# A change to a kernel

A Trainium2 kernel in raw Bass. Each change is traced through the code before it is run; then its result is given, and at the end why.

## The inputs

From the reference program:

~~~python
D_MODEL = 1024
BATCH = 1
SEQ = 128
DEPTH = 1
DEC_BATCH = 1
DEC_SEQ = 512
PAST_LEN = 128
GRID_W = 64
SSD_EXPAND = 2
SSD_D_INNER = SSD_EXPAND * D_MODEL
SSD_HEADDIM = 64
SSD_HEADS = SSD_D_INNER // SSD_HEADDIM
SSD_GROUPS = 8
D_STATE = 128
CONV_W = 5
CHUNK = 128
XBC_DIM = SSD_D_INNER + 2 * SSD_GROUPS * D_STATE
N_HEADS = 16
N_KV_HEADS = 4
HEAD_DIM = D_MODEL // N_HEADS
Q_BLOCK = 128
ROPE_THETA = 10000.0
N_KEYS = 128
N_EXPERTS = N_KEYS * N_KEYS
PEER_HEADS = 8
PEER_TOPK = 16
PEER_DQ = 256
TOK_BLOCK = 128
EPS = 1e-6
IN_SIZES = (SSD_D_INNER, XBC_DIM, SSD_HEADS, SSD_HEADS, N_HEADS * HEAD_DIM,
            N_KV_HEADS * HEAD_DIM, N_KV_HEADS * HEAD_DIM, D_MODEL, D_MODEL)
IN_DIM = SSD_D_INNER + XBC_DIM + 2 * SSD_HEADS + N_HEADS * HEAD_DIM + 2 * N_KV_HEADS * HEAD_DIM + 2 * D_MODEL
kernel_name = "hybrid_ssd_gqa_peer_diffusion_step"
~~~

The reference program's inputs, by name, type and shape:

~~~text
x_prompt: float32 [1, 128, 1024]
x_sample: float32 [1, 512, 1024]
cache_k: float32 [1, 1, 128, 4, 64]
cache_v: float32 [1, 1, 128, 4, 64]
state_ssm_fwd: float32 [1, 1, 32, 64, 128]
state_ssm_bwd: float32 [1, 1, 32, 64, 128]
c: float32 [1, 1024]
c_ctx: float32 [1024]
w_ada: float32 [1, 1024, 6144]
b_ada: float32 [1, 6144]
norm1_w: float32 [1, 1024]
norm2_w: float32 [1, 1024]
w_in: float32 [1, 1024, 9792]
conv_w: float32 [1, 5, 4096]
conv_b: float32 [1, 4096]
a_log_f: float32 [1, 32]
a_log_b: float32 [1, 32]
dt_bias_f: float32 [1, 32]
dt_bias_b: float32 [1, 32]
d_skip: float32 [1, 32]
ssd_norm_w: float32 [1, 2048]
w_ssd_out: float32 [1, 2048, 1024]
q_norm_w: float32 [1, 64]
k_norm_w: float32 [1, 64]
w_attn_out: float32 [1, 1024, 1024]
w_o: float32 [1, 1024, 1024]
w_pq: float32 [1, 1024, 2048]
peer_keys: float32 [1, 8, 2, 128, 128]
peer_u: float32 [1, 16384, 1024]
peer_v: float32 [1, 16384, 1024]
final_norm_w: float32 [1024]
~~~

## The kernel

This version passes the check below. Parts that the changes do not touch are left out, as marked.

~~~python
from contextlib import ExitStack
import concourse.bass as bass
from concourse import mybir
F32 = mybir.dt.float32
F32R = mybir.dt.float32r
U32 = mybir.dt.uint32
BF16 = mybir.dt.bfloat16
ALU = mybir.AluOpType
ACT = mybir.ActivationFunctionType
AX = mybir.AxisListType
P = 128
D = 1024
KD = D // P
T = 640
NT = T // P
TH = T // 2
EPS = 1e-6
# ... lines 18 to 25 left out
NTS = 2
TS = NTS * P
# ... lines 28 to 38 left out
N_SO = 8
# ... lines 40 to 51 left out
U_SO = U_ZG + N_ZG
U_O = U_SO + N_SO
# ... lines 54 to 58 left out
def group(t):
    return 0 if t == 0 else 1
class Stream:
    def __init__(self, nc, K):
        self.nc, self.K = nc, K
    def load(self, sp, n, slot):
        K = self.K
# ... lines 66 to 70 left out
        K = self.K
# ... lines 72 to 75 left out
    def lo(self, dve, n, slot):
        K = self.K
        dve.wait_ge(K.w_hi_done, n + 1)
        self.nc.vector.tensor_tensor(K.wlo[slot][:, :], K.raw[slot][:, :], K.whi[slot][:, :].bitcast(F32),
                                     ALU.subtract).then_inc(K.w_lo_done, 1)
# ... lines 81 to 87 left out
def phase_modulate(nc, K, ctx):
    S = Stream(nc, K)
    sem = K.phase_semaphores(ctx)
    sb = lambda n, s, d=F32: ctx.enter_context(nc.sbuf_tensor(n, s, d))
# ... lines 92 to 110 left out
    ps_x = [[quarters(K.bank[b]) for b in pair] for pair in ((0, 1), (2, 3), (4, 7))]
# ... lines 112 to 115 left out
    sq_done = sem("m_sq"); ms_done = sem("m_ms"); rt_done = sem("m_rt"); rstd_done = sem("m_rstd")
    xn_done = sem("m_xn"); xT_done = sem("m_xT"); xT_ev = sem("m_xT_ev"); dt_mm = sem("m_dt_mm"); dt_ev = sem("m_dt_ev"); hf_done = sem("m_hf"); hhi_done = sem("m_hhi"); hlo_done = sem("m_hlo")
# ... lines 118 to 153 left out
    def _(act):
# ... lines 155 to 160 left out
        for t in range(NT):
            if t:
                act.wait_ge(sq_done, t)
            nc.scalar.activation(sq, xt[:, t, :], ACT.Square, accum_out=ssq[:, t:t + 1]).then_inc(sq_done, 1)
        act.wait_ge(ms_done, 1)
        nc.scalar.activation(rstd[:, :], ssq[:, :], ACT.Sqrt).then_inc(rt_done, 1)
        for t in range(NT):
            for h in range(2):
                act.wait_ge(xT_done, 2 * t + h + 1)
                nc.scalar.activation(xT[:, 4 * h:4 * h + 4, t * P:(t + 1) * P], ps_x[t % 3][h][:, :, :], ACT.Copy).then_inc(xT_ev, 1)
# ... lines 171 to 178 left out
        for kd in range(KD):
            for g, cols in ((group(0), slice(0, P)), (group(1), slice(P, T))):
                nc.scalar.activation(xT[:, kd, cols], xT[:, kd, cols], ACT.Identity, scale=K.mul1[:, kd, g:g + 1],
                                     bias=K.add1[:, kd, g:g + 1]).then_inc(hf_done, 1)
# ... lines 183 to 188 left out
    def _(dve):
        K.enter(dve)
        def split(kd):
            dve.wait_ge(hf_done, 2 * kd + 2)
            nc.vector.tensor_copy(K.hT[0][:, kd, :], xT[:, kd, :]).then_inc(hhi_done, 1)
            dve.wait_ge(hhi_done, kd + 1)
            nc.vector.tensor_tensor(K.hT[1][:, kd, :], xT[:, kd, :], K.hT[0][:, kd, :].bitcast(F32), ALU.subtract).then_inc(hlo_done, 1)
        nc.vector.memset(ps_row[:, :], 0.0).then_inc(row_zero, 1)
        dve.wait_ge(sq_done, NT)
        nc.vector.tensor_scalar(ssq[:, :], ssq[:, :], 1.0 / D, EPS, ALU.mult, ALU.add).then_inc(ms_done, 1)
        dve.wait_ge(rt_done, 1)
        nc.vector.reciprocal(rstd[:, :], rstd[:, :]).then_inc(rstd_done, 1)
        dve.wait_ge(rstd_done, 1)
        for t in range(NT):
            nc.vector.tensor_scalar(xt[:, t, :], xt[:, t, :], rstd[:, t:t + 1], None, ALU.mult).then_inc(xn_done, 1)
# ... lines 204 to 217 left out
        nc.vector.tensor_tensor(dtwl[:, :], dtw[:, :], dtwh[:, :].bitcast(F32), ALU.subtract).then_inc(dtw_lo, 1)
        S.lo(dve, 0, 0)
        for kd in range(KD):
# ... lines 221 to 223 left out
    K.x_turned, K.ada_taken, K.steps_split, K.steps_moved, K.lows_done = xT_done, ada_used, dtw_lo, dt_ev, hlo_done
    K.steps_mm, K.masks_made = dt_mm, iota_done
    @block.tensor
    def _(pe):
        K.enter(pe)
        pe.sem_inc(K.hilo_free, 2)
        def transposes(t):
            pe.wait_ge(xn_done, t + 1)
            for h in range(2):
                if t >= 3:
                    pe.wait_ge(xT_ev, 2 * (t - 3) + h + 1)
                for k in range(4):
                    kd = 4 * h + k
# ... lines 237 to 261 left out
        for kd in range(KD):
            pe.wait_ge(hlo_done, kd + 1)
# ... lines 264 to 273 left out
def phase_tokens(nc, K, ctx):
    S = Stream(nc, K)
    sem = K.phase_semaphores(ctx)
    sb = lambda n, s, d=F32: ctx.enter_context(nc.sbuf_tensor(n, s, d))
    PAIRS = N_TOK // 2
    QH, KH = 8, NKV
    PARTS = (3, 4, 2, 5)
# ... lines 281 to 286 left out
    bias = sb("dt_bias", [P, 64]); nega = sb("nega", [P, 64])
# ... lines 288 to 295 left out
    ss = [sb(f"q_ss{i}", [P, QH]) for i in range(2)]
# ... lines 297 to 302 left out
    mm_done = sem("t_mm"); sq_done = sem("t_sq"); ms_done = sem("t_ms"); rt_done = sem("t_rt"); x_read = sem("t_x_read")
    v_done = sem("t_v"); src_done = sem("t_src"); ck_done = sem("t_ck"); k0_done = sem("t_k0"); tr_done = sem("t_tr"); tr_ev = sem("t_tr_ev")
# ... lines 305 to 325 left out
    def _(sp):
# ... lines 327 to 339 left out
        sp.dma_start(bias[:, 0:32], bc(K.dt_bias_f)).then_inc(par_in, 16)
        sp.dma_start(bias[:, 32:64], bc(K.dt_bias_b)).then_inc(par_in, 16)
# ... lines 342 to 351 left out
        for j in range(4):
            for i, part in enumerate((2, 5)):
                sp.dma_start(b_row[32 * j:32 * j + 2, i * UC:(i + 1) * UC],
                             K.b_ada[:, part * D + j * UC:part * D + (j + 1) * UC].partition_broadcast(2).rearrange("a o d -> a (o d)")).then_inc(brow_in, 16)
# ... lines 356 to 369 left out
        for j in range(4):
            for i in range(2):
                sp.dma_start(K.gates[0:2, i * D + j * UC:i * D + (j + 1) * UC], b_row[32 * j:32 * j + 2, i * UC:(i + 1) * UC]).then_inc(g_out, 16)
# ... lines 373 to 378 left out
    def _(pool):
# ... lines 380 to 383 left out
        for n, w in enumerate((wq, wk)):
            for f in range(2):
                part = w[:, :].rearrange("p (a f d) -> p a f d", a=2, f=2)[:, :, f, :].unsqueeze(1).to_broadcast([P, 4, 2, 16])
# ... lines 387 to 392 left out
    def _(act):
        K.enter(act)
        def square(i, t):
            act.wait_ge(mm_done, NT * i + t + 1)
            n = (QH if i < 2 else KH) * HD
            nc.scalar.activation(sq[t % 2][:, 0:n], ps[t][:, 0:n], ACT.Square).then_inc(sq_done, 1)
            if i == 2:
                nc.scalar.activation(K.vals[:, t, :], ps[t][:, n:2 * UC], ACT.Copy).then_inc(v_done, 1)
        def root(i, t):
            c = NT * i + t
            act.wait_ge(ms_done, c + 1)
            n = QH if i < 2 else KH
            nc.scalar.activation(ss[c % 2][:, 0:n], ss[c % 2][:, 0:n], ACT.Sqrt).then_inc(rt_done, 1)
        def evacuate(g):
            n = turn[g]
            act.wait_ge(tr_done, n + 1)
# ... lines 409 to 418 left out
        nc.scalar.activation(ex[:, :, :], ax[:, :, :], ACT.Exp, scale=-1.0).then_inc(ex_done, 1)
# ... lines 420 to 454 left out
    def _(dve):
# ... lines 456 to 462 left out
        def normed(i, t):
# ... lines 464 to 467 left out
            dve.wait_ge(sq_done, c + 1)
            link(nc.vector.tensor_reduce(s, heads(sq[t % 2][:, 0:n * HD]), axis=AX.X, op=ALU.add))
            nc.vector.tensor_scalar(s, s, 1.0 / HD, EPS, ALU.mult, ALU.add).then_inc(ms_done, 1)
            dve.wait_ge(rt_done, c + 1)
# ... lines 472 to 477 left out
            if turn[g] >= 3 and g >= 4:
                dve.wait_ge(tr_done, turn[g - 3] + 1)
            kd = o[:, :].rearrange("p (h c d) -> p h c d", h=KH, c=2)
            if t == 0:
# ... lines 482 to 484 left out
                else:
# ... lines 486 to 488 left out
                    nc.vector.tensor_copy(kd[:, :, 1, :], heads(kn0[:, :])).then_inc(src_done, 1)
# ... lines 490 to 504 left out
            if i == 2:
                nc.vector.tensor_copy(kd[:, :, 1, :], kd[:, :, 0, :]).then_inc(src_done, 1)
# ... lines 507 to 535 left out
        for i in range(PAIRS):
# ... lines 537 to 541 left out
            if i == 0:
                dve.wait_ge(small, 32)
                dve.wait_ge(tr_done, turn[COLS] + 1)
# ... lines 545 to 550 left out
                nc.vector.tensor_copy(K.add2[:, :, :], modc[:, 0:8, :]).then_inc(scale_done, 1)
                nc.vector.tensor_scalar(K.mul2[:, :, :], modc[:, 8:16, :], 1.0, None, ALU.add).then_inc(scale_done, 1)
                dve.wait_ge(scale_done, 2)
                for g in range(2):
                    nc.vector.tensor_tensor(K.mul2[:, :, g], K.mul2[:, :, g], n2[:, :], ALU.mult).then_inc(scale_done, 1)
# ... lines 556 to 562 left out
    def _(pe):
# ... lines 564 to 572 left out
        def transposes(g):
# ... lines 574 to 588 left out
            mm.then_inc(tr_done, 1)
# ... lines 590 to 646 left out
def phase_attention(nc, K, ctx):
    S = Stream(nc, K)
    sem = K.phase_semaphores(ctx)
    sb = lambda n, s, d=F32: ctx.enter_context(nc.sbuf_tensor(n, s, d))
    SCALE = float(HD) ** -0.5
    STEPS = [(hp, qt) for hp in range(NH // 2) for qt in range(1, NT)]
    PARTS = [(hp, half) for hp in range(NH // 2) for half in range(2)]
# ... lines 654 to 702 left out
    def _(pe):
# ... lines 704 to 730 left out
        def pv(i):
            hp, half = PARTS[i]
            kv = slice((hp // 2) * HD, (hp // 2 + 1) * HD)
            rows = [slice(64 * e, 64 * e + 64) for e in range(2)]
            pe.wait_ge(ptev, 2 * (4 * hp + 2 * half + 2))
# ... lines 736 to 743 left out
        def piece(p):
            m, half = p // 2, p % 2
# ... lines 746 to 776 left out
    def _(dve):
# ... lines 778 to 788 left out
        def normalise(j, e):
            dve.wait_ge(exp_done, 2 * j + e + 1)
            n = 2 if first(j) else 1
            nc.vector.reciprocal(rc[:, j, e, 0:n], sm[:, j, e, 0:n]).then_inc(rc_done, 1)
# ... lines 793 to 797 left out
        def output(i):
            hp, half = PARTS[i]
            dve.wait_ge(pv_done, i + 1)
            if half == 0:
                nc.vector.tensor_copy(K.QT[:, hp, 0:P], ps_o[:, 2 * P:3 * P])
            at = P + 2 * P * half
# ... lines 804 to 817 left out
        for j in range(J + 2):
# ... lines 819 to 828 left out
            if j == 1:
                S.lo(dve, U_SSD + 1, 1)
            if j in LO_AT and j < J:
                S.lo(dve, U_SSD + LO_AT[j] + 2, LO_AT[j] % 2)
# ... lines 833 to 838 left out
        K.last_output = lambda dve: output(len(PARTS) - 1)
        K.last_convolution = last_convolution
        K.leave(dve)
    @block.scalar
    def _(act):
        K.enter(act)
        act.wait_ge(zero, 1)
        def exponentials(j, e):
# ... lines 847 to 849 left out
            ins = nc.scalar.activation(prob[j % 2][:, e, :], scores[:, e, :], ACT.Exp, bias=nb[:, j, e, 0:1], scale=SCALE,
                                       accum_out=sm[:, j, e, 0:1])
            if first(j):
                ins = nc.scalar.activation(prob0[:, e, :], scores0[:, e, :], ACT.Exp, bias=nb[:, j, e, 1:2], scale=SCALE,
                                           accum_out=sm[:, j, e, 1:2])
# ... lines 855 to 891 left out
        K.last_silu = lambda act: silu(GROUPS - 1)
        K.leave(act)
    K.last_store, K.xc_out = (lambda sp: store_xc(sp, GROUPS - 1)), xc_out
    K.all_sums, K.outputs_copied = pv_done, oev
def phase_attn_out(nc, K, ctx):
    S = Stream(nc, K)
    sem = K.phase_semaphores(ctx)
    sb = lambda n, s, d=F32: ctx.enter_context(nc.sbuf_tensor(n, s, d))
# ... lines 900 to 923 left out
    def _(pe):
        K.enter(pe)
        for i in range(N_AT):
# ... lines 927 to 931 left out
            for m in range(2):
                for k in range(KD):
                    if i == 0 and m == 0 and k % 2 == 0:
                        pe.wait_ge(ol_done, k // 2 + 1)
                    cols = slice(m * P, (m + 1) * P)
# ... lines 937 to 963 left out
    def _(dve):
        K.enter(dve)
        for q in range(4):
# ... lines 967 to 969 left out
            nc.vector.tensor_tensor(oT[1][:, 2 * q:2 * q + 2, :], K.QT[:, 2 * q:2 * q + 2, :],
                                    oT[0][:, 2 * q:2 * q + 2, :].bitcast(F32), ALU.subtract).then_inc(ol_done, 1)
        S.lo(dve, U_AT + 1, 1)
        K.last_convolution(dve)
        for i in range(N_AT - 1):
            S.lo(dve, U_AT + i + 2, i % 2)
        K.leave(dve)
    K.yb_evicted, K.yb_out = ev_done, out_done
def phase_ssd(nc, K, ctx):
    S = Stream(nc, K)
    sem = K.phase_semaphores(ctx)
    sb = lambda n, s, d=F32: ctx.enter_context(nc.sbuf_tensor(n, s, d))
# ... lines 982 to 1015 left out
    z_mm, z_copied, z_silu, gz_done, sq_done = sem("s_zmm"), sem("s_zcp"), sem("s_zsilu"), sem("s_gz"), sem("s_sq_done")
# ... lines 1017 to 1100 left out
    def _(pool):
# ... lines 1102 to 1105 left out
        def build_rT(b):
# ... lines 1107 to 1110 left out
            for r, part in ((0, dAh[:, c, at:at + HPG].bitcast(F32)), (1, K.dtA[:, c, at:at + HPG])):
                ins = nc.gpsimd.tensor_tensor(rT[:, 0, r], per_head(part, P), K.tri_le[:, :].unsqueeze(1).to_broadcast([P, HPG, P]), ALU.mult)
# ... lines 1113 to 1126 left out
        def skip(b):
# ... lines 1128 to 1130 left out
            if b >= 2:
                pool.wait_ge(sq_done, b - 1)
# ... lines 1133 to 1157 left out
    def _(pe):
# ... lines 1159 to 1208 left out
        def piece(u, i):
# ... lines 1210 to 1213 left out
            if s == 0:
                n, tc = u // 2 * NT + i, slice(i * P, (i + 1) * P)
# ... lines 1216 to 1221 left out
            else:
                m, half = i // 2, i % 2
                n = u // 2 * 2 + m
                if half == 0 and n:
                    pe.wait_ge(g_copied, n)
                cols = slice(m * P, (m + 1) * P)
                for k in range(4 * half, 4 * half + 4):
# ... lines 1229 to 1233 left out
                if half:
# ... lines 1235 to 1256 left out
    def _(act):
# ... lines 1258 to 1279 left out
        def backward_rT(b):
            g, c = b // NT, b % NT
            for r, part in ((0, dAh[:, :, :].bitcast(F32)), (1, K.dtA)):
                for h in range(HPG):
                    at = 4 * g + HEADS + h
                    ins = nc.scalar.activation(rT[:, 1, r, h, :], K.tri_ge[:, :], ACT.Copy, scale=part[:, c, at:at + 1])
# ... lines 1286 to 1291 left out
        def evacuate(u, i):
            if u % 2 == 0:
# ... lines 1294 to 1296 left out
                if u >= 4:
                    f = n - 2 * NT
                    act.wait_ge(sq_done, f + 1)
# ... lines 1300 to 1313 left out
        def squares(f):
            g, c = f // NT, f % NT
            act.wait_ge(gz_done, f + 1)
            nc.scalar.activation(xd[f % 2][:, :], zst[g % 2][:, c, :], ACT.Square, accum_out=K.ssq[:, c, g:g + 1]).then_inc(sq_done, 1)
# ... lines 1318 to 1340 left out
    def _(dve):
        K.enter(dve)
        dve.wait_ge(dA_hi, 1)
        nc.vector.tensor_tensor(K.dtA[:, :, :], K.dtA[:, :, :], dAh[:, :, :].bitcast(F32), ALU.subtract).then_inc(dA_lo, 1)
# ... lines 1345 to 1394 left out
        for q in range(SLOTQ + 1):
            a, b, f = ssd_steps(q)
            if q == 1:
                S.lo(dve, U_ZG + 1, 1)
# ... lines 1399 to 1406 left out
            for u in last_pieces(q - 1):
                S.lo(dve, U_ZG + u + 2, u % 2)
        K.leave(dve)
def phase_ssd_out(nc, K, ctx):
    S = Stream(nc, K)
    sem = K.phase_semaphores(ctx)
    sb = lambda n, s, d=F32: ctx.enter_context(nc.sbuf_tensor(n, s, d))
# ... lines 1414 to 1417 left out
    K.merged_hi_last = sb("o_mhl", [P, 2, T], F32R)
# ... lines 1419 to 1421 left out
    wc = sb("o_wc", [P, NK]); ss = sb("o_ss", [P, NT]); rrow = sb("o_rrow", [P, T])
    with ExitStack() as rows_ctx:
        y = [rows_ctx.enter_context(nc.sbuf_tensor(f"o_y{i}", [P, NT, GW], F32)) for i in range(3)]
    K.merged_hi = sb("o_mh", [P, 6, T], F32R)
    ps = [[ctx.enter_context(nc.psum_tensor(f"o_ps{s}{i}", [P, 512], F32)) for i in range(4)] for s in range(2)]
    diag = mb[1][:, 0, :].rearrange("p (t c) -> p t c", t=NT)
    HALF = (slice(0, 3), slice(3, NT))
    ld = [sem("o_ld0"), sem("o_ld1")]
    y_in = [sem(f"o_y_in{i}") for i in range(3)]; w_in = sem("o_w_in")
    ss_done = sem("o_ss_done"); ms_done = sem("o_ms"); rt_done = sem("o_rt"); r_done = sem("o_r"); diag_done = sem("o_diag_done")
    row_mm = sem("o_row_mm"); row_done = sem("o_row"); tr_done = sem("o_tr"); hi_done = sem("o_hi"); lo_done = sem("o_lo")
# ... lines 1433 to 1440 left out
    def columns(b):
        return slice(HALF[b].start * P, HALF[b].stop * P)
    block = K.block
    @block.sync
    def _(sp):
        K.enter(sp)
        def rows(g):
            if g >= 3:
                sp.wait_ge(tr_done, 4 * (g - 2))
# ... lines 1450 to 1473 left out
    def _(pe):
# ... lines 1475 to 1485 left out
        def transposes(k):
# ... lines 1487 to 1492 left out
            for b in range(2):
# ... lines 1494 to 1496 left out
                mm.then_inc(tr_done, 1)
        def product(kk, s, m, wh, wl):
            k, cols = kk % KD, slice(m * P, (m + 1) * P)
# ... lines 1500 to 1503 left out
        def weights(half):
            return [x[half][:, :].rearrange("p (k c) -> p k c", k=KD) for x in (K.whi, K.wlo)]
# ... lines 1506 to 1508 left out
        for kk in range(NK):
            half = kk // KD
            if kk % KD == 0:
                S.ready(pe, U_SO + half)
            pe.wait_ge(lo_done, 2 * kk + 2)
            for m in range(2):
                mm = product(kk, 0, m, *weights(half))
# ... lines 1516 to 1521 left out
        for c in range(1, 4):
            pe.wait_ge(K.so_free, 4 * c + 4)
            for half in range(2):
                S.ready(pe, 2 * c + (U_SO + half))
                for m in range(2):
                    for k in range(KD):
                        mm = product(half * KD + k, c % 2, m, *weights(half))
                if half:
# ... lines 1530 to 1543 left out
    def _(act):
        K.enter(act)
        def high(k):
            for b in range(2):
                act.wait_ge(tr_done, 2 * k + b + 1)
                nc.scalar.activation(K.yT[0][:, k, columns(b)], tr_bank(k, b)[:, 0:width(b)], ACT.Copy, scale=wc[:, k:k + 1]).then_inc(hi_done, 1)
# ... lines 1550 to 1552 left out
        act.wait_ge(ms_done, 1)
        nc.scalar.activation(ss[:, :], ss[:, :], ACT.Sqrt).then_inc(rt_done, 1)
        act.wait_ge(r_done, 1)
        for t in range(NT):
            nc.scalar.activation(diag[:, t, :], K.ident[:, :], ACT.Copy, scale=ss[:, t:t + 1]).then_inc(diag_done, 1)
# ... lines 1558 to 1578 left out
        S.hi(act, U_O + 1, 1)
        K.leave(act)
    @block.vector
    def _(dve):
        K.enter(dve)
        def low(k):
            for b in range(2):
                dve.wait_ge(hi_done, 2 * k + b + 1)
                nc.vector.scalar_tensor_tensor(K.yT[1][:, k, columns(b)], tr_bank(k, b)[:, 0:width(b)], wc[:, k:k + 1],
                                               K.yT[0][:, k, columns(b)].bitcast(F32), ALU.mult, ALU.subtract).then_inc(lo_done, 1)
        def merged_low(c):
            dve.wait_ge(mh, c + 1)
            nc.vector.tensor_tensor(K.merged_lo[:, 2 * c:2 * c + 2, :], K.merged[:, 2 * c:2 * c + 2, :],
                                    merged_high_of(c).bitcast(F32), ALU.subtract).then_inc(ml, 1)
        nc.vector.tensor_reduce(ss[:, :], K.ssq[:, :, :], axis=AX.X, op=ALU.add).then_inc(ss_done, 1)
        dve.wait_ge(ss_done, 1)
        nc.vector.tensor_scalar(ss[:, :], ss[:, :], 1.0 / DI, EPS, ALU.mult, ALU.add).then_inc(ms_done, 1)
        dve.wait_ge(rt_done, 1)
        nc.vector.reciprocal(ss[:, :], ss[:, :]).then_inc(r_done, 1)
        dve.wait_ge(w_in, 16)
        for k in range(NK):
            low(k)
            if k == 14:
                S.lo(dve, U_SO + 2, 0)
        for c in range(4):
            s = c % 2
            if c:
                S.lo(dve, 2 * c + (U_SO + 2), 0)
# ... lines 1607 to 1617 left out
            dve.wait_ge(other, c + 1)
            nc.vector.tensor_tensor(K.merged[:, 2 * c:2 * c + 2, :], mb[s][:, :, :], ga[s][:, :, :], ALU.add).then_inc(added, 1)
            if c < 3:
                S.lo(dve, 2 * c + (U_SO + 3), 1)
        merged_low(3)
        S.lo(dve, U_O + 1, 1)
        K.leave(dve)
    K.all_products, K.merged_split = mm_done, ml
def phase_mix_out(nc, K, ctx):
    S = Stream(nc, K)
    sem = K.phase_semaphores(ctx)
    sb = lambda n, s, d=F32: ctx.enter_context(nc.sbuf_tensor(n, s, d))
    high = lambda k: K.merged_hi[:, k, :] if k < 6 else K.merged_hi_last[:, k - 6, :]
    x = sb("x_x", [P, NT, D]); g1 = sb("x_g1", [P, 2, D])
    sb("x_place_of_the_high_parts", [P, 2, T], F32R)
    scratch = sb("x_scratch", [P, 4 * D + 2 * UC])
    flat = scratch[:, :]
    hfS = [flat[:, i * D:(i + 1) * D].rearrange("p (k c) -> p k c", k=KD) for i in range(2)]
# ... lines 1636 to 1649 stand in the diff
        K.enter(sp)
        sp.wait_ge(K.all_products, 4)
        sp.dma_start(x[:, :, :], K.x.rearrange("(t p) d -> p t d", p=P)).then_inc(x_in, 16)
        for g in range(2):
            sp.dma_start(g1[:, g, :], K.gates[g:g + 1, 0:D].partition_broadcast(P).rearrange("p o d -> p (o d)")).then_inc(x_in, 16)
        for n in range(U_O, U_PQ):
            S.load(sp, n + 3, (n + 3) % 2)
        for t in range(NT):
            sp.wait_ge(res, NT + t + 1)
# ... lines 1659 to 1667 stand in the diff
    def _(pe):
        K.enter(pe)
        def transposes(t):
            pe.wait_ge(xn_done, t + 1)
# ... lines 1672 to 1678 stand in the diff
        for n in range(U_O, U_PQ):
            i, s = (n - U_O) // 2, n % 2
            S.ready(pe, n)
            wh, wl = (w[s][:, :].rearrange("p (k c) -> p k c", k=KD) for w in (K.whi, K.wlo))
            def product(t, k):
                tc = slice(t * P, (t + 1) * P)
                return mm3(nc, ps[t][:, s * UC:(s + 1) * UC], (high(k)[:, tc], K.merged_lo[:, k, tc]),
                           (wh[:, k, :], wl[:, k, :]), k == 0, k == KD - 1)
            if n == U_O:
                pe.wait_ge(K.so_free, 8 + 4 * 3)
                for k in range(KD):
                    if k % 2 == 0:
                        pe.wait_ge(K.merged_split, k // 2 + 1)
                    for t in range(NT - 1):
                        product(t, k)
                pe.wait_ge(K.so_free, 8 + 4 * 4)
            for t in range(NT - 1 if n == U_O else 0, NT):
                if i and s == 0:
                    pe.wait_ge(scaled, t + 1)
                for k in range(KD):
                    mm = product(t, k)
                if s == 1:
                    mm.then_inc(mm_done, 1)
            pe.drain().then_inc(K.hilo_free, 1)
        for t in range(NT):
            transposes(t)
        K.leave(pe)
# ... lines 1706 to 1730 stand in the diff
            if t:
                modulated(t - 1)
            if t == 3:
                S.hi(act, U_PQ + 1, 1)
        modulated(NT - 1)
        K.leave(act)
    @block.vector
    def _(dve):
        K.enter(dve)
        def residual(i, t):
            n = NT * i + t
            dve.wait_ge(mm_done, n + 1)
            cols = slice(i * 512, (i + 1) * 512)
            if n:
                dve.wait_ge(res, n)
            nc.vector.tensor_tensor(tmp, ps[t][:, :], g1[:, group(t), cols], ALU.mult).then_inc(scaled, 1)
# ... lines 1747 to 1771 stand in the diff
            if t < NT:
                normed(t)
            if t + 1 < NT:
                residual(1, t + 1)
            if t == 0:
                S.lo(dve, U_PQ, 0)
# ... lines 1778 to 1783 stand in the diff
    S = Stream(nc, K)
    sem = K.phase_semaphores(ctx)
    sb = lambda n, s, d=F32: ctx.enter_context(nc.sbuf_tensor(n, s, d))
    LOW = -3.0e38
    keys = sb("r_keys", [P, 2 * PH, NKEYS])
    q = [sb(f"r_q{i}", [P, 2, T]) for i in range(2)]
    sc = [sb(f"r_sc{i}", [P, NT, 2, NKEYS]) for i in range(2)]
    v16 = sb("r_v16", [P, NT, 2, TOPK]); i16 = sb("r_i16", [P, NT, 2, TOPK], U32); f16 = sb("r_f16", [P, NT, 2, TOPK], BF16)
    NC = 64
    cand = sb("r_cand", [P, NT, NC])
    bv = sb("r_bv", [P, NT, TOPK])
    ki = sb("r_ki", [P, 3, NT, TOPK], U32); kf = sb("r_kf", [P, 3, NT * TOPK])
    ka = sb("r_ka", [P, 3, NT * TOPK]); kp = sb("r_kp", [P, 2, NT * TOPK]); kc = sb("r_kc", [P, 2, NT, TOPK], BF16)
    name = sb("r_name", [P, 2, TOPK]); names = sb("r_names", [P, 2, TOPK, TOPK], BF16)
    eq = sb("r_eq", [P, 2, NT, TOPK, TOPK], BF16)
    fr = sb("r_fr", [P, 2, NT, TOPK, TOPK], BF16); f_done = sem("r_f_done"); fr_done = sem("r_fr_done"); bs = sb("r_bs", [P, NT, TOPK]); be = sb("r_be", [P, NT, TOPK])
    sm = sb("r_sm", [P, NT])
    slots = sb("r_slots", [P, 3, NT, SLOTS])
    PART = (slice(0, TS), slice(TS, T))
# ... lines 1803 to 1819 left out
    tr_done = sem("r_tr"); ev_done = sem("r_ev")
# ... lines 1821 to 1851 left out
    def _(pe):
        K.enter(pe)
        def queries(h, s):
# ... lines 1855 to 1858 left out
            for m in range(2):
                for k in range(KD):
                    cols = slice(m * P, (m + 1) * P)
                    for lhs, r, first, last in ((wh, 0, k == 0, False), (wh, 1, False, False), (wl, 0, False, k == KD - 1)):
                        for h, part in enumerate((K.h2S, K.h2D)):
                            mm = nc.tensor.matmul(ps[2 * m + h], lhs[:, k, cols], part[r][:, k, :], start=first, stop=last)
# ... lines 1865 to 1895 left out
        for t in range(NTD):
            if t:
                pe.wait_ge(ev_done, t)
            for r in range(3):
                mm = nc.tensor.transpose(ps_t[:, r, :], slots[:, r, NTS + t, :], K.ident[:, :])
            mm.then_inc(tr_done, 1)
        K.leave(pe)
    @block.scalar
    def _(act):
# ... lines 1905 to 1956 left out
        for t in range(NTD):
            act.wait_ge(tr_done, t + 1)
# ... lines 1959 to 1961 left out
    def _(dve):
# ... lines 1963 to 1976 left out
        def search(h, s):
# ... lines 1978 to 1988 left out
            S.lo(dve, h + U_PQ + 2, h % 2)
            dve.wait_ge(top_done, h + 1)
            top16([(cand[:, t], bv[:, t, :], ki[:, 2, t, :]) for t in range(NT)])
            nc.vector.tensor_tensor(bs[:, :, :], bv[:, :, :], bv[:, :, 0:1].to_broadcast([P, NT, TOPK]), ALU.subtract).then_inc(sub_done, 1)
# ... lines 1993 to 2003 left out
            stage([nc.vector.tensor_tensor(kcf[:, 1], kp[:, 1], kf[:, 2], ALU.subtract)])
# ... lines 2005 to 2011 left out
        def look_up(h):
            slot = slice(TOPK * h, TOPK * (h + 1))
# ... lines 2014 to 2021 left out
        def weights(h):
            slot = slice(TOPK * h, TOPK * (h + 1))
            dve.wait_ge(be_done, h + 1)
            stage([nc.vector.tensor_reduce(sm[:, :], be[:, :, :], axis=AX.X, op=ALU.add)])
            stage([nc.vector.reciprocal(sm[:, :], sm[:, :])])
# ... lines 2027 to 2037 left out
        nc.vector.scalar_tensor_tensor(K.sidx[:, :, :], slots[:, 0, 0:NTS, :], float(NKEYS), slots[:, 1, 0:NTS, :], ALU.mult, ALU.add).then_inc(chain, 1)
        nc.vector.tensor_copy(K.sgate[:, :, :], slots[:, 2, 0:NTS, :]).then_inc(chain, 1)
        K.leave(dve)
G_PAIRED = 5
def phase_gates(nc, K, ctx):
    sem = K.phase_semaphores(ctx)
    sb = lambda n, s, d=F32: ctx.enter_context(nc.sbuf_tensor(n, s, d))
# ... lines 2045 to 2047 left out
    hots = [sb("e_hot", [P, Q, P])] + [v.rearrange("p (q c) -> p q c", q=Q) for v in
            [K.ysum[:, i, :] for i in range(2)] + [K.h32[:, :, :].rearrange("p k t -> p (k t)")[:, i * D:(i + 1) * D] for i in range(3)]]
# ... lines 2050 to 2058 left out
    K.ae_in = sem("p_ae_in"); K.ve_in = [sem("p_ve_in0"), sem("p_ve_in1")]
    K.gate_products, K.gates_copied, K.rows_copied, K.last_gates = mm_done, ev_done, row_done, stage[(BLOCKS - 1) % 2]
    block = K.block
    @block.sync
    def _(sp):
# ... lines 2064 to 2067 left out
        sp.wait_ge(row_mm, NTS)
# ... lines 2069 to 2099 left out
    def _(pe):
        K.enter(pe)
        def rows(t):
            if t:
                pe.wait_ge(row_done, 2 * t)
            for k in range(KD):
                o = ps_h[k // 4][:, k % 4, :]
                nc.tensor.matmul(o, K.h2S[0][:, k, t * P:(t + 1) * P], identr[:, :], start=True, stop=False)
                mm = nc.tensor.matmul(o, K.h2S[1][:, k, t * P:(t + 1) * P], identr[:, :], start=False, stop=True)
            mm.then_inc(row_mm, 1)
        pe.wait_ge(id_done, 1)
        for g in range(ALL):
            if g < NTS:
# ... lines 2113 to 2124 left out
    def _(act):
        K.enter(act)
        nc.scalar.activation(identr[:, :], K.ident[:, :], ACT.Copy).then_inc(id_done, 1)
        for g in range(ALL):
            if g < NTS:
# ... lines 2130 to 2141 left out
def phase_experts(nc, K, ctx):
    sem = K.phase_semaphores(ctx)
    sb = lambda n, s, d=F32: ctx.enter_context(nc.sbuf_tensor(n, s, d))
# ... lines 2145 to 2152 left out
    sb("p_place_of_the_early_rows", [P, 4 * D])
# ... lines 2154 to 2157 left out
    AE, VE = K.hidden_early, K.v_rows_early
    uv = sb("p_uv", [P, RING, 2 * D])
# ... lines 2160 to 2162 left out
    ss = sb("p_ss", [P, NT])
    gate2 = K.raw[0][:, 0:D]
    norm_w = K.raw[1][:, 0:D]
    res = [ys[:, 0, :]] + [VE[i][:, j, :] for i in range(2) for j in range(2)]
    fin = uv[:, 3:6, :].rearrange("p a d -> p (a d)")[:, 0:NT * D].rearrange("p (t d) -> p t d", t=NT)
    sq = uv[:, 6, 0:D]
# ... lines 2169 to 2179 left out
    scaled = sem("p_scaled"); summed = sem("p_summed"); sq_done = sem("p_sq_done"); ms_done = sem("p_ms"); rt_done = sem("p_rt")
    r_done = sem("p_r"); o_done = sem("p_o"); out = sem("p_out")
# ... lines 2182 to 2186 left out
    def _(sp):
# ... lines 2188 to 2214 left out
        for r in range(R):
# ... lines 2216 to 2233 left out
            if r == TILE0 + 2:
                sp.wait_ge(dot_done, SLOTS)
                sp.dma_start(K.hrow[:, 0, :], K.gates[0:1, D:2 * D].partition_broadcast(P).rearrange("p o d -> p (o d)")).then_inc(gate0_in, 16)
# ... lines 2237 to 2240 left out
        for t in range(1, NT):
            sp.dma_start(res[t], K.x2_dram[t * P:(t + 1) * P, :]).then_inc(res_in, 16)
        sp.wait_ge(K.w_lo_done, U_EXP + 2 * R - 1)
        sp.dma_start(gate2, K.gates[1:2, D:2 * D].partition_broadcast(P).rearrange("p o d -> p (o d)")).then_inc(gate_in, 16)
        sp.wait_ge(K.w_lo_done, U_EXP + 2 * R)
        sp.dma_start(norm_w, K.final_norm_w.partition_broadcast(P).rearrange("p o d -> p (o d)")).then_inc(norm_in, 16)
        for t in range(NT - 1):
            sp.wait_ge(o_done, t + 1)
            sp.dma_start(K.out_y[t * P:(t + 1) * P, :], res[t]).then_inc(out, 16)
        for d in range(2):
            cols = slice(d * 512, (d + 1) * 512)
            sp.wait_ge(o_done, NT + d)
            sp.dma_start(K.out_y[T - P:T, cols], res[NT - 1][:, cols]).then_inc(out, 16)
# ... lines 2254 to 2256 left out
    def _(pool):
        K.enter(pool)
        for k in range(NTS * SLOTS):
# ... lines 2260 to 2272 left out
    def _(pe):
        K.enter(pe)
        def hidden(r):
# ... lines 2276 to 2278 left out
            for m in range(2):
                if r:
                    pe.wait_ge(a_done, 2 * r + (m - 1))
                for k in range(KD):
                    cols = slice(m * P, (m + 1) * P)
                    nc.tensor.matmul(ps_a[m][:, :], wh[:, k, cols], K.h2D[0][:, k, :], start=k == 0, stop=False)
                    nc.tensor.matmul(ps_a[m][:, :], wh[:, k, cols], K.h2D[1][:, k, :], start=False, stop=False)
                    mm = nc.tensor.matmul(ps_a[m][:, :], wl[:, k, cols], K.h2D[0][:, k, :], start=False, stop=k == KD - 1)
                mm.then_inc(a_mm, 1)
        def output(r):
# ... lines 2289 to 2295 left out
            for o, (t, d) in enumerate(OUTS):
                tc, dc = slice(t * P, (t + 1) * P), slice(d * 512, (d + 1) * 512)
# ... lines 2298 to 2313 left out
        pe.wait_ge(K.rows_copied, 2 * NTS)
# ... lines 2315 to 2323 left out
    def _(act):
# ... lines 2325 to 2340 left out
        def slot_gelu(r, part):
            at = 8 * (r % 2)
            a, b = (0, COUNT[r] - 2) if part == 0 else (COUNT[r] - 2, COUNT[r])
            act.wait_ge(dot_done, FIRST[r] + b)
            nc.scalar.activation(sg[:, at + a:at + b], sa[:, at + a:at + b], ACT.Gelu_apprx_tanh).then_inc(sg_done, 1)
        for r in range(R):
# ... lines 2347 to 2359 left out
            if r == SQUARE0:
                act.wait_ge(summed0, 1)
                nc.scalar.activation(K.hrow[:, 0, :], res[0], ACT.Square, accum_out=ss[:, 0:1]).then_inc(sq_done, 1)
        for t in range(NT + 1):
            if 1 <= t < NT:
                act.wait_ge(summed, t)
                act.wait_ge(sq_done, t)
                nc.scalar.activation(sq, res[t], ACT.Square, accum_out=ss[:, t:t + 1]).then_inc(sq_done, 1)
            if t:
                act.wait_ge(ms_done, t)
                nc.scalar.activation(ss[:, t - 1:t], ss[:, t - 1:t], ACT.Sqrt).then_inc(rt_done, 1)
        K.leave(act)
    @block.vector
    def _(dve):
# ... lines 2374 to 2377 left out
        def split_lo(unit):
            slot = slot_of(unit)
            dve.wait_ge(K.w_hi_done, unit + 1)
            nc.vector.tensor_tensor(K.wlo[slot][:, :], K.raw[slot][:, :], K.whi[slot][:, :].bitcast(F32),
                                    ALU.subtract).then_inc(K.w_lo_done, 1)
# ... lines 2383 to 2394 left out
        def w_lo(r):
# ... lines 2396 to 2398 left out
            nc.vector.tensor_tensor(Wl[r % 2][:, :, :], A[:, :, :], Wh[r % 2][:, :, :].bitcast(F32), ALU.subtract).then_inc(wl_done, 1)
        def dot(r, j):
# ... lines 2401 to 2403 left out
            nc.vector.tensor_tensor_reduce(uv[:, b, 0:D], uv[:, b, 0:D], K.hrow[:, t, :], 1.0, 0.0, ALU.mult, ALU.add,
                                           sa[:, at:at + 1]).then_inc(dot_done, 1)
        def slot_weight(r, part):
            a, b = (0, COUNT[r] - 2) if part == 0 else (COUNT[r] - 2, COUNT[r])
            at, k = 8 * (r % 2), FIRST[r] + a
            dve.wait_ge(sg_done, 2 * r + part + 1)
            nc.vector.tensor_tensor(sw[:, at + a:at + b], sg[:, at + a:at + b],
                                    K.sgate[:, k // SLOTS, k % SLOTS:k % SLOTS + b - a], ALU.mult).then_inc(sw_done, 1)
            dve.wait_ge(sw_done, 2 * r + part + 1)
        def take(r, j):
# ... lines 2414 to 2417 left out
            nc.vector.scalar_tensor_tensor(ys[:, t, :], uv[:, b, D:2 * D], sw[:, at:at + 1], ys[:, t, :], ALU.mult, ALU.add).then_inc(v_done, 1)
        for r in range(R):
# ... lines 2420 to 2450 left out
            if r == GATE0:
                dve.wait_ge(gate0_in, 16)
                dve.wait_ge(v_done, SLOTS)
                nc.vector.tensor_tensor(res[0], res[0], K.hrow[:, 0, :], ALU.mult).then_inc(gated0, 1)
            if r == ADD0:
                dve.wait_ge(res0_in, 16)
                nc.vector.tensor_tensor(res[0], res[0], K.hrow[:, 0, :], ALU.add).then_inc(summed0, 1)
        def residual(t):
            if t < NTS:
                nc.vector.tensor_tensor(fin[:, t, :], ys[:, t, :], gate2, ALU.mult).then_inc(scaled, 2)
            else:
                for d in range(2):
                    cols = slice(d * 512, (d + 1) * 512)
                    nc.vector.tensor_tensor(fin[:, t, cols], ps_y[2 * (t - NTS) + d][:, :], gate2[:, cols], ALU.mult).then_inc(scaled, 1)
            dve.wait_ge(scaled, 2 * t)
            nc.vector.tensor_tensor(res[t], res[t], fin[:, t, :], ALU.add).then_inc(summed, 1)
        def mean_square(t):
            dve.wait_ge(sq_done, t + 1)
            nc.vector.tensor_scalar(ss[:, t:t + 1], ss[:, t:t + 1], 1.0 / D, EPS, ALU.mult, ALU.add).then_inc(ms_done, 1)
        def norm(t):
            dve.wait_ge(rt_done, t + 1)
            nc.vector.reciprocal(ss[:, t:t + 1], ss[:, t:t + 1]).then_inc(r_done, 1)
            dve.wait_ge(r_done, t + 1)
            for cols in (slice(0, D),) if t < NT - 1 else (slice(0, 512), slice(512, D)):
                nc.vector.scalar_tensor_tensor(res[t][:, cols], res[t][:, cols], ss[:, t:t + 1], norm_w[:, cols], ALU.mult, ALU.mult).then_inc(o_done, 1)
# ... lines 2476 to 2478 left out
        dve.wait_ge(v_done, NTS * SLOTS)
        for t in range(NT + 2):
            if NTS <= t < NT - 1:
                dve.wait_ge(y_tile, t - NTS + 1)
# ... lines 2483 to 2491 left out
def run_phase(nc, K, phase, begins=True, ends=True):
    if begins:
        K.new_ctx, K.new_sems, K.phases_left = ExitStack(), [], K.phases_run
# ... lines 2495 to 2497 left out
        def sem(name):
            sems.append(sem_ctx.enter_context(nc.semaphore(name)))
            return sems[-1]
# ... lines 2501 to 2511 left out
    K.phase_semaphores, K.clear_previous, K.enter, K.leave = phase_semaphores, clear_previous, enter, leave
# ... lines 2513 to 2516 left out
        K.previous_ctx, K.previous_sems = K.new_ctx, K.new_sems
def build(nc, K):
    ctx = ExitStack()
    with ctx:
        sb = lambda n, s, d=F32: ctx.enter_context(nc.sbuf_tensor(n, s, d))
        sem = lambda n: ctx.enter_context(nc.semaphore(n))
        K.raw = [sb(f"w_raw{i}", [P, 8 * UC]) for i in range(2)]
        K.whi = [sb(f"w_hi{i}", [P, 8 * UC], F32R) for i in range(2)]
        K.wlo = [sb(f"w_lo{i}", [P, 8 * UC], F32R) for i in range(2)]
        K.w_loaded = [sem("w_loaded0"), sem("w_loaded1")]
        K.previous_ctx, K.previous_sems = ExitStack(), []
        K.left, K.phases_run = sem("phases_left"), 0
        K.block = ctx.enter_context(nc.Block())
        K.w_hi_done, K.w_lo_done, K.hilo_free = (sem(n) for n in ("w_hi_done", "w_lo_done", "hilo_free"))
        K.ident, K.ones, K.iota = sb("ident", [P, P]), sb("ones", [P, P]), sb("iota", [P, P])
        K.tri_le, K.tri_gt, K.tri_ge, K.tri_lt = (sb(n, [P, P]) for n in ("tri_le", "tri_gt", "tri_ge", "tri_lt"))
        K.mul1, K.add1, K.mul2, K.add2 = (sb(n, [P, KD, 2]) for n in ("mul1", "add1", "mul2", "add2"))
        K.silu_c = sb("silu_c", [P, KD, 2])
        K.ssq = sb("ssd_ssq", [P, NT, GROUPS])
        K.dt, K.dtA = sb("dt", [P, NT, 64]), sb("dtA", [P, NT, 64])
        K.decay = sb("decay", [P, 6, NT * HEADS])
        with ExitStack() as h_ctx:
            K.hT = [h_ctx.enter_context(nc.sbuf_tensor(f"hT{i}", [P, KD, T], F32R)) for i in range(2)]
            with ExitStack() as o:
                K.QT = o.enter_context(nc.sbuf_tensor("QT", [P, KD, T], F32))
                with ExitStack() as kv:
# ... lines 2543 to 2545 left out
                    with ExitStack() as banks:
                        K.bank = [K.pieces[:, 0, :], K.pieces[:, 1, :]]
                        K.bank += [banks.enter_context(nc.psum_tensor(f"t_bank{i}", [P, 2 * UC], F32)) for i in range(2, 8)]
# ... lines 2549 to 2553 left out
        K.so_free = sem("so_free")
        with ExitStack() as m:
            K.merged = m.enter_context(nc.sbuf_tensor("merged", [P, KD, T], F32))
        K.merged_lo = sb("merged_lo", [P, KD, T], F32R)
# ... lines 2558 to 2560 left out
        K.h2D = [sb(f"h2D{i}", [P, KD, TD], F32R) for i in range(2)]
        flat = K.merged[:, :, :].rearrange("p k t -> p (k t)")
        K.hrow, K.ysum = (flat[:, i * NTS * D:(i + 1) * NTS * D].rearrange("p (t d) -> p t d", t=NTS) for i in range(2))
        K.sidx, K.sgate = (flat[:, 4 * D + i * NTS * SLOTS:4 * D + (i + 1) * NTS * SLOTS].bitcast(d).rearrange("p (t s) -> p t s", t=NTS)
                           for i, d in enumerate((U32, F32)))
        K.g_out = [sem("g_out0"), sem("g_out1")]
        K.gathered = [sem(f"gathered{b}") for b in range(RING)]
        with ExitStack() as s:
            v_at = nc.sbuf_base
            K.h2S = [s.enter_context(nc.sbuf_tensor(f"h2S{i}", [P, KD, TS], F32R)) for i in range(2)]
# ... lines 2571 to 2573 left out
            K.v_rows_early = [nc.alloc_sbuf_tensor_at(f"p_ve{i}", [P, 2, D], F32, offset=v_at + i * 8 * D) for i in range(2)]
            K.hidden_early = nc.alloc_sbuf_tensor_at("p_ae", [P, 2, TD], F32, offset=nc.sbuf_base + 9 * 4 * P + 16 * 4 * D)
            run_phase(nc, K, phase_route)
            run_phase(nc, K, phase_gates, ends=False)
        run_phase(nc, K, phase_experts, begins=False)
# ... lines 2579 to 2582 left out
def kernel(**inputs):
# ... lines 2584 to 2593 left out
    ssd = np.stack([pack_units(xs), pack_units(np.stack([bc.reshape(D, 8, P), cc.reshape(D, 8, P)], 2).reshape(D, 2048))], 1).reshape(16, P, 2048)
# ... lines 2595 to 2597 left out
    v = a["peer_v"][0].reshape(64, 2, P, D).transpose(0, 2, 1, 3).reshape(64, P, 2048)
    u_early = u[list(EARLY)].reshape(len(EARLY), P, 8, 2, P).transpose(0, 3, 1, 2, 4).reshape(len(EARLY), 2, P, D)
# ... lines 2600 to 2607 left out
    arrays = {
# ... lines 2609 to 2624 left out
        "final_norm_w": a["final_norm_w"].reshape(1, D),
# ... lines 2626 to 2629 left out
    K = Shared()
    for name, v in arrays.items():
        setattr(K, name, nc.dram_tensor("in_" + name, v.shape, F32, kind="ExternalInput").ap())
    outs = {"y": (T, D), "new_k": (P, 256), "new_v": (P, 256), "new_sf": (P, HEADS, HP), "new_sb": (P, HEADS, HP)}
# ... lines 2634 to 2638 left out
        setattr(K, name, nc.dram_tensor(name, shape, F32, kind="Internal").ap())
# ... lines 2640 to 2645 left out
~~~

## The check

Each version is built for the chip and then run in the instruction-level simulator with its race detector on. The run must end, and the outputs must be finite and agree with the reference within bounds. A version can fail by a data race, a semaphore race, a deadlock, NaN or inf, wrong values, a read of memory that it has not written, or a refusal by the build. The simulator fills memory that was never written with NaN and refuses most reads of bytes that still belong to an earlier tile. The race detector takes semaphore waits and drains, with what follows from them, as order. Queue order serves between TensorE's matmuls and transposes, except in the row-tile case below; on another engine it does not order a compute instruction's write after an earlier compute instruction's read, whatever the distance. It also counts as data races, when nothing orders them, two engines on one PSUM bank and 32-partition quadrant, reads included; two matmuls from different row tiles of one tiling mode into one bank and quadrant; and two Pool instructions in which different Q7 cores both read or both write the same 16 partitions, the cores being counted from each operand's start partition. A wait on an engine's compute instruction covers its earlier compute instructions. Most reads of SBUF or PSUM bytes last written under another tensor's name are refused, padding included.

## Change 1, to the kernel above

~~~diff
--- before.py
+++ after.py
@@ -1636,14 +1636,15 @@
     xn = [flat[:, (2 + i) * D:(3 + i) * D] for i in range(2)]
     tmp = flat[:, 4 * D:4 * D + 2 * UC]
     hf = lambda t: hfS[t] if t < NTS else K.h32[:, :, (t - NTS) * P:(t - NTS + 1) * P]
-    ss = sb("x_ss", [P, NT])
+    ss = sb("x_ss", [P, 2, NT])
     ps = [ctx.enter_context(nc.psum_tensor(f"x_ps{t}", [P, 2 * UC], F32)) for t in range(NT)]
     ps_x = [ctx.enter_context(nc.psum_tensor(f"x_px{i}", [P, 4, P], F32)) for i in range(3)]
     x_in = sem("x_x_in"); mm_done = sem("x_mm")
     scaled = sem("x_scaled"); res = sem("x_res"); sq_done = sem("x_sq"); ms_done = sem("x_ms"); rt_done = sem("x_rt")
     r_done = sem("x_r"); xn_done = sem("x_xn"); tr_done = sem("x_tr"); hf_done = sem("x_hf_done"); hh = sem("x_hh"); hl = sem("x_hl")
-    x_out = sem("x_out")
+    x_out = sem("x_out"); sq0_done = sem("x_sq0"); hv_done = sem("x_hv_done")
     half = lambda t, h: 2 * t + h
+    ON_ACT = 4
     block = K.block
     @block.sync
     def _(sp):
@@ -1659,9 +1660,15 @@
             sp.dma_start(K.x2_dram[t * P:(t + 1) * P, :], x[:, t, :]).then_inc(x_out, 16)
             sp.wait_ge(x_out, 16 * (t + 1))
         K.leave(sp)
+    def part(t):
+        return (K.h2S, slice(t * P, (t + 1) * P)) if t < NTS else (K.h2D, slice((t - NTS) * P, (t - NTS + 1) * P))
     @block.gpsimd
     def _(pool):
         K.enter(pool)
+        for t in range(NT):
+            (high_part, low_part), tc = part(t)
+            pool.wait_ge(hh, t + 1)
+            nc.gpsimd.tensor_tensor(low_part[:, :, tc], hf(t), high_part[:, :, tc].bitcast(F32), ALU.subtract).then_inc(hl, 1)
         K.clear_previous(pool)
         K.leave(pool)
     @block.tensor
@@ -1672,7 +1679,11 @@
             for h in range(2):
                 n = half(t, h)
                 if n >= 3:
-                    pe.wait_ge(hf_done, 4 * (n - 2))
+                    before, side = (n - 3) // 2, (n - 3) % 2
+                    if side:
+                        pe.wait_ge(hv_done, (KD - ON_ACT) * (before + 1))
+                    else:
+                        pe.wait_ge(hf_done, ON_ACT * (before + 1))
                 for k in range(4):
                     mm = nc.tensor.transpose(ps_x[n % 3][:, k, :], xn[t % 2][:, (4 * h + k) * P:(4 * h + k + 1) * P], K.ident[:, :])
                 mm.then_inc(tr_done, 1)
@@ -1706,25 +1717,31 @@
     @block.scalar
     def _(act):
         K.enter(act)
+        def first_squares(t):
+            act.wait_ge(res, t + 1)
+            if t >= 2:
+                act.wait_ge(sq0_done, t - 1)
+            nc.scalar.activation(xn[t % 2][:, 0:512], x[:, t, 0:512], ACT.Square, accum_out=ss[:, 0, t:t + 1]).then_inc(sq0_done, 1)
         def squares(t):
             act.wait_ge(res, NT + t + 1)
             if t >= 2:
                 act.wait_ge(tr_done, 2 * (t - 1))
-            nc.scalar.activation(xn[t % 2], x[:, t, :], ACT.Square, accum_out=ss[:, t:t + 1]).then_inc(sq_done, 1)
+            nc.scalar.activation(xn[t % 2][:, 512:D], x[:, t, 512:D], ACT.Square, accum_out=ss[:, 1, t:t + 1]).then_inc(sq_done, 1)
         def root(t):
             act.wait_ge(ms_done, t + 1)
-            nc.scalar.activation(ss[:, t:t + 1], ss[:, t:t + 1], ACT.Sqrt).then_inc(rt_done, 1)
+            nc.scalar.activation(ss[:, 0, t:t + 1], ss[:, 0, t:t + 1], ACT.Sqrt, scale=1.0 / D).then_inc(rt_done, 1)
         def modulated(t):
-            for h in range(2):
-                n = half(t, h)
+            for kd in range(ON_ACT):
+                n = half(t, kd // 4)
                 act.wait_ge(tr_done, n + 1)
-                for k in range(4):
-                    kd = 4 * h + k
-                    nc.scalar.activation(hf(t)[:, kd, :], ps_x[n % 3][:, k, :], ACT.Identity,
-                                         scale=K.mul2[:, kd, group(t):group(t) + 1],
-                                         bias=K.add2[:, kd, group(t):group(t) + 1]).then_inc(hf_done, 1)
+                nc.scalar.activation(hf(t)[:, kd, :], ps_x[n % 3][:, kd % 4, :], ACT.Identity,
+                                     scale=K.mul2[:, kd, group(t):group(t) + 1],
+                                     bias=K.add2[:, kd, group(t):group(t) + 1]).then_inc(hf_done, 1)
         for n in range(U_O, U_PQ - 1):
             S.hi(act, n + 2, n % 2)
+            if n == U_O + 1:
+                for t in range(NT):
+                    first_squares(t)
         for t in range(NT):
             squares(t)
             root(t)
@@ -1747,25 +1764,31 @@
             dve.wait_ge(scaled, n + 1)
             nc.vector.tensor_tensor(x[:, t, cols], x[:, t, cols], tmp, ALU.add).then_inc(res, 1)
         def normed(t):
+            dve.wait_ge(sq0_done, t + 1)
             dve.wait_ge(sq_done, t + 1)
-            nc.vector.tensor_scalar(ss[:, t:t + 1], ss[:, t:t + 1], 1.0 / D, EPS, ALU.mult, ALU.add).then_inc(ms_done, 1)
+            nc.vector.tensor_scalar(ss[:, 0, t:t + 1], ss[:, 0, t:t + 1], ss[:, 1, t:t + 1], EPS * D, ALU.add, ALU.add).then_inc(ms_done, 1)
             dve.wait_ge(rt_done, t + 1)
-            nc.vector.reciprocal(ss[:, t:t + 1], ss[:, t:t + 1]).then_inc(r_done, 1)
+            nc.vector.reciprocal(ss[:, 0, t:t + 1], ss[:, 0, t:t + 1]).then_inc(r_done, 1)
             dve.wait_ge(r_done, t + 1)
             if t >= 2:
                 dve.wait_ge(tr_done, 2 * (t - 1))
-            nc.vector.tensor_scalar(xn[t % 2], x[:, t, :], ss[:, t:t + 1], None, ALU.mult).then_inc(xn_done, 1)
+            nc.vector.tensor_scalar(xn[t % 2], x[:, t, :], ss[:, 0, t:t + 1], None, ALU.mult).then_inc(xn_done, 1)
+        def modulated(t):
+            n = half(t, 1)
+            dve.wait_ge(tr_done, n + 1)
+            for kd in range(ON_ACT, KD):
+                nc.vector.tensor_scalar(hf(t)[:, kd, :], ps_x[n % 3][:, kd % 4, :], K.mul2[:, kd, group(t):group(t) + 1],
+                                        K.add2[:, kd, group(t):group(t) + 1], ALU.mult, ALU.add).then_inc(hv_done, 1)
         def split(t):
-            dve.wait_ge(hf_done, KD * (t + 1))
-            part = K.h2S if t < NTS else K.h2D
-            tc = slice(t * P, (t + 1) * P) if t < NTS else slice((t - NTS) * P, (t - NTS + 1) * P)
-            nc.vector.tensor_copy(part[0][:, :, tc], hf(t)).then_inc(hh, 1)
-            dve.wait_ge(hh, t + 1)
-            nc.vector.tensor_tensor(part[1][:, :, tc], hf(t), part[0][:, :, tc].bitcast(F32), ALU.subtract).then_inc(hl, 1)
+            dve.wait_ge(hf_done, ON_ACT * (t + 1))
+            dve.wait_ge(hv_done, (KD - ON_ACT) * (t + 1))
+            (high_part, _), tc = part(t)
+            nc.vector.tensor_copy(high_part[:, :, tc], hf(t)).then_inc(hh, 1)
         dve.wait_ge(x_in, 48)
         for t in range(NT):
             residual(0, t)
-        S.lo(dve, U_O + 2, 0)
+            if t == 0:
+                S.lo(dve, U_O + 2, 0)
         S.lo(dve, U_O + 3, 1)
         residual(1, 0)
         for t in range(NT + 1):
@@ -1778,6 +1801,7 @@
             if t == 4:
                 S.lo(dve, U_PQ + 1, 1)
             if t:
+                modulated(t - 1)
                 split(t - 1)
         K.leave(dve)
 def phase_route(nc, K, ctx):
~~~

### Trace

1. Hunks in the diff's order.
- Declarations: `ss` grows from [P, NT] to [P, 2, NT]; semaphores `sq0_done` and `hv_done` are new; `ON_ACT = 4`.
- Helper `part(t)` moves to function scope. Pool gains the five low-part subtractions, waiting `hh` and incrementing `hl`.
- PE: the wait before a reused `ps_x` bank is split by parity into `hf_done` and `hv_done`.
- ACT: `first_squares` writes `xn[t % 2][:, 0:512]` and `ss[:, 0, t]`; `squares` takes columns 512 to 1023 and `ss[:, 1, t]`; `root` scales by 1/D; `modulated` keeps kd 0..3.
- DVE: `normed` adds the two sums; `modulated` does kd 4..7; `split` only copies; `S.lo(dve, U_O + 2, 0)` moves behind `residual(0, 0)`.

2. Declarations. `ss` grows by 20 bytes a partition, two semaphores are added, and `ss` is allocated after `scratch`, so no earlier tensor moves. The PSUM set is unchanged: five `x_ps` banks and three `x_px` banks. The total semaphore count is not printed in full.

3. The Pool instruction. `nc.gpsimd.tensor_tensor(low_part[:, :, tc], hf(t), high_part[:, :, tc].bitcast(F32), ALU.subtract)` has three [128, 8, 128] operands. Is any in PSUM, which Pool cannot reach? `hf(t)` is `hfS` in `scratch`, or `K.h32`, and both parts are SBUF tensors. All start at partition 0, so by the core-to-partition mapping in the Trainium skill's GPSIMD reference each core stays on its own 16 partitions. The five outputs are disjoint: columns t·128 of `h2S[1]` for t = 0, 1, then columns 0, 128, 256 of `h2D[1]`. No Pool instruction reads another's output.

4. Is Pool ordered behind all writers of `hf(t)`? `pool.wait_ge(hh, t + 1)` follows the DVE copy. That copy followed `hf_done >= 4(t+1)`, which covers ACT's four, and `hv_done >= 4(t+1)`, which covers DVE's four. Only DVE raises `hh`, in tile order. Each tile has its own `hf` area, so nothing in this phase overwrites it while Pool reads.

5. Removed from DVE: `dve.wait_ge(hh, t + 1)` and the subtraction. No later DVE instruction here reads `h2S` or `h2D`. `hl` has no waiter in the printed phase, and no semaphore is handed on after `K.leave(dve)`. Readers in the route phase therefore rest on `K.enter` and `K.leave`; their bodies are left out. Pool's work stands before its `K.leave(pool)`, and `phase_ssd` also has Pool arithmetic in a phase.

6. Delayed `K.clear_previous(pool)`: can an engine need that clear before Pool gets `hh` = 5? The body is left out. Every wait printed in this phase names a semaphore of this phase, a weight semaphore, or a handed-on one raised by a compute engine. None shows a dependence on the clear.

7. PE parity. n = 3: `before` 0, side 0, waits `hf_done` 4; bank 0 held n = 0, the first half of tile 0, which ACT reads. n = 4: side 1, `hv_done` 4; bank 1 held n = 1, read by DVE. n = 5: `before` 1, `hf_done` 8 for n = 2. n = 6: `hv_done` 8 for n = 3. n = 7: `hf_done` 12. n = 8: `hv_done` 12 for n = 5. n = 9: `before` 3, `hf_done` 16 for n = 6. Each count is exactly the old reader's last increment.

8. ACT and DVE reading PSUM together: can they share a bank? ACT reads even n, DVE odd n. A clash needs numbers three apart, for instance n = 3 on DVE with n = 0 on ACT. PE's write of n = 3 follows `hf_done` 4, and DVE follows `tr_done` 4. The reverse, n = 6 against n = 3, goes through `hv_done` 8. Neighbours n and n + 1 lie in different banks.

9. `first_squares`. It stands after ACT's high part of U_O + 3. x columns 0..511 are final once `residual(0, t)` raises `res` to t + 1; `residual(1, t)` touches 512..1023 only. In `xn[0]`, t = 2 waits `sq0_done` 1 and t = 4 waits 3; in `xn[1]`, t = 3 waits 2. Would `normed(0)` overwrite `xn[0]` while `first_squares(4)` still writes it? Its own `sq0_done >= 1` would not suffice, but `sq_done >= 1` comes from `squares(0)`, behind all five on ACT, and a wait on an engine's compute instruction covers its earlier compute instructions. `squares(2)` waits `tr_done` 2, so tile 0 has been transposed; `squares(4)` waits 6.

10. The xn bytes are now written earlier in time. Could the preceding phase still use them? `first_squares(0)` needs `res` 1, hence `mm_done` 1, hence PE past `K.merged_split` 4 and `so_free` 20, and `x_in` behind `all_products` 4. DVE's last split waited for ACT's merged high parts, which also covers earlier ACT reads. Remaining DMA and Pool uses are in left-out lines; the printed ones feed these products.

11. Statistics. `accum_out` writes `ss[:, 0, t]` and `ss[:, 1, t]` before `normed` reads them under both waits. The `tensor_scalar` has one [P,1] F32 scalar and an immediate. It gives sum + 1024·EPS, and Sqrt with scale 1/1024 gives sqrt(mean + EPS). `ms_done`, `rt_done` and `r_done` order the chain.

12. DVE `modulated`: PSUM input, SBUF F32 output, both scalars F32 [P,1]; the Trainium skill's scalar-operand rule asks for one shared dtype. The result, x·mul2 + add2, matches ACT's affine. `split` waits `hv_done`, closing the same-engine read after write.

13. Deadlock, weights first. `S.lo(U_O + 2)` after `residual(0, 0)` needs only ACT's high part, issued before `first_squares`, which needs PE done with U_O. By `mm_done` 1 PE is already in U_O + 1. Then residuals 1..4 raise `scaled` to 5 and `res` to 5, freeing PE's U_O + 2 and `first_squares`. ACT's high part of U_PQ needs U_O + 2 consumed, which follows. `S.lo(U_O + 3)` needs only the high part ahead of `first_squares`.

14. Deadlock, tile loop. DVE t = 1: `normed(1)` with ACT `root(1)`, then `modulated(0)` at `tr_done` 2, `split(0)` after ACT `modulated(0)`. t = 2: DVE `modulated(1)` needs `tr_done` 4; PE's n = 3 needs `hf_done` 4, already issued. t = 4: `normed(4)` needs `tr_done` 6, met by `hf_done` 8; `modulated(3)` needs n = 7 with `hf_done` 12 from ACT at t = 3. Last: ACT `modulated(4)` needs n = 8 with `hv_done` 12; DVE's needs n = 9 with `hf_done` 16. No cycle forms.

15. Weighing. No fault was found. The riskiest new access is the whole-row `xn` write in `normed(0)` after five early squares, closed by `dve.wait_ge(sq_done, t + 1)`. What remains open is the unseen `clear_previous` and `leave`. The forecast is a pass.

Verdict before the run: it passes the check (chance of passing: 86 in 100).

### Result

The version passed the check. It also gave the right result on a Trainium2 chip.

## Why change 1 passed

A near version failed with a data race:

~~~text
PsumBankConflict: PSUM bank conflict (core 0): Activation READ(x_px1) and the earlier DVE READ(x_px1) both use PSUM bank 6, partitions 0-31, and nothing orders them: the earlier instruction is DVE instruction #1206 and engine Activation is only synchronized with DVE instructions through #1199.
[cut]
~~~

From that version to this one:

~~~diff
--- before.py
+++ after.py
@@ -1645,5 +1645,5 @@
     x_out = sem("x_out"); sq0_done = sem("x_sq0"); hv_done = sem("x_hv_done")
     half = lambda t, h: 2 * t + h
-    ON_ACT = 5
+    ON_ACT = 4
     block = K.block
     @block.sync
@@ -1681,7 +1681,8 @@
                 if n >= 3:
                     before, side = (n - 3) // 2, (n - 3) % 2
-                    pe.wait_ge(hf_done, ON_ACT * before + (ON_ACT if side else 4))
                     if side:
                         pe.wait_ge(hv_done, (KD - ON_ACT) * (before + 1))
+                    else:
+                        pe.wait_ge(hf_done, ON_ACT * (before + 1))
                 for k in range(4):
                     mm = nc.tensor.transpose(ps_x[n % 3][:, k, :], xn[t % 2][:, (4 * h + k) * P:(4 * h + k + 1) * P], K.ident[:, :])
~~~

The place that could most easily have broken is the sharing of `ps_x` between two readers. ACT and DVE both read after `tr_done`, and no semaphore orders one reader against the other within a tile. The message and the Trainium skill's PSUM page give the same rule: ScalarE and VectorE must not touch one bank and 32-partition quadrant unordered, reads included.

`ON_ACT = 4` keeps it right. `for kd in range(ON_ACT):` with `n = half(t, kd // 4)` gives ACT only the even n, and DVE's `for kd in range(ON_ACT, KD):` uses only `n = half(t, 1)`, the odd n. At one tile the banks differ. A bank comes round after three n. Then `pe.wait_ge(hv_done, (KD - ON_ACT) * (before + 1))` or its `hf_done` twin makes PE wait for the old reader, and the new reader waits for PE through `tr_done`.

With `ON_ACT = 5`, ACT also takes kd 4, which lies in n = 2t + 1, the bank DVE reads for kd 5 to 7. The message shows this: Activation and DVE both reading `x_px1` in bank 6, unordered. `x_px1` holds n = 1, 4 and 7; the pair is likely tile 0's n = 1. The near version on a chip: not run.

The trace in hindsight. The forecast was right. Steps 7 and 8 decide it: ACT on even n, DVE on odd n, and a reused bank waiting for its old reader. Recounted, n = 3 to 9 wait `hf_done` 4, `hv_done` 4, `hf_done` 8, `hv_done` 8, `hf_done` 12, `hv_done` 12, `hf_done` 16, as written. Step 15 ranked the `xn` write above the PSUM split, where the near version failed. Steps 5, 6, 10 and 13 lean on left-out bodies: `enter`, `leave`, `clear_previous`, `S.hi`, and the increments of `so_free`. The result settles their open doubts for this version: the route phase's reads of Pool's low parts and the weight waits raised no fault.

To carry over. When PSUM evacuation is split between ScalarE and VectorE, check that the split point falls on a bank boundary or that a wait orders one reader against the other, so that the two never read one bank and quadrant unordered, and that each reused bank's wait names the engine that read it last.
